# A change to a kernel

A Trainium2 kernel in raw Bass. Each change is traced through the code before it is run; then its result is given, and at the end why.

## The inputs

From the reference program:

~~~python
D_MODEL = 1024
BATCH = 1
SEQ = 512
DEPTH = 1
N_MIXERS = 2
MEM_LEN = 256
D_FF = 2752
LN_EPS = 1e-5
ALPHA = (2 * DEPTH) ** 0.25
BETA_INIT = (8 * DEPTH) ** -0.25
GDN_HEADS = 6
GDN_DK = 128
GDN_DV = 128
GDN_W = GDN_HEADS * GDN_DV
GDN_CONV = 4
GDN_CHUNK = 64
DSA_HEADS = 12
DSA_DH = 64
DSA_W = DSA_HEADS * DSA_DH
DSA_KV_RANK = 256
IDX_HEADS = 8
IDX_DIM = 64
TOPK_MAX = 256
Q_BLOCK = 128
MEM_HEADS = 4
MEM_DH = 64
MEM_W = MEM_HEADS * MEM_DH
GDN_IN = 4 * GDN_W + 2 * GDN_HEADS + MEM_W
DSA_IN = DSA_W + DSA_KV_RANK + IDX_HEADS * IDX_DIM + IDX_DIM + IDX_HEADS + MEM_W
MIX_OUT = GDN_W + MEM_W
kernel_name = "hybrid_gdn_dsa_macaron_deepnorm"
~~~

The reference program's inputs, by name, type and shape:

~~~text
x: float32 [1, 512, 1024]
mem: float32 [1, 256, 1024]
l0_ffn1_w_in: float32 [1024, 5504]
l0_ffn1_w_out: float32 [2752, 1024]
l0_ln1_g: float32 [1024]
l0_ln1_b: float32 [1024]
l0_w_in: float32 [1024, 3340]
l0_conv_w: float32 [4, 2304]
l0_a_log: float32 [6]
l0_dt_bias: float32 [6]
l0_onorm_g: float32 [128]
l0_w_mem_kv: float32 [1024, 512]
l0_w_o: float32 [1024, 1024]
l0_ln2_g: float32 [1024]
l0_ln2_b: float32 [1024]
l0_ffn2_w_in: float32 [1024, 5504]
l0_ffn2_w_out: float32 [2752, 1024]
l0_ln3_g: float32 [1024]
l0_ln3_b: float32 [1024]
l1_ffn1_w_in: float32 [1024, 5504]
l1_ffn1_w_out: float32 [2752, 1024]
l1_ln1_g: float32 [1024]
l1_ln1_b: float32 [1024]
l1_w_in: float32 [1024, 1864]
l1_kv_norm_g: float32 [256]
l1_w_uk: float32 [12, 64, 256]
l1_w_uv: float32 [12, 256, 64]
l1_kidx_ln_g: float32 [64]
l1_kidx_ln_b: float32 [64]
l1_w_mem_kv: float32 [1024, 512]
l1_w_o: float32 [1024, 1024]
l1_ln2_g: float32 [1024]
l1_ln2_b: float32 [1024]
l1_ffn2_w_in: float32 [1024, 5504]
l1_ffn2_w_out: float32 [2752, 1024]
l1_ln3_g: float32 [1024]
l1_ln3_b: float32 [1024]
~~~

## The kernel

This version passes the check below. Parts that the changes do not touch are left out, as marked.

~~~python
from contextlib import ExitStack
import concourse.bass as bass
from concourse import mybir
P = 128
T = 512
D = 1024
F = 2752
KC = D // P
TC = T // P
FC = F // P
FR = F - FC * P
NB_IN = 2 * FC + 1
NB_OUT = FC + 1
RING = 4
# ... lines 15 to 18 left out
HG = H // G
TAPS = 4
BASE = 32
# ... lines 22 to 24 left out
M = 256
MC = M // P
MDH = 64
NK, NQ, NV, NG = 0, H, 2 * H, 3 * H
# ... lines 29 to 37 left out
MIX = FFN1 + NB_IN + NB_OUT
# ... lines 39 to 42 left out
WO = QKV + 3 * H
FFN2 = WO + KC
def build(nc, a, out):
    with ExitStack() as ctx:
        def sb(name, shape, dt=F32):
            return ctx.enter_context(nc.sbuf_tensor(name, shape, dt))
        def sem(name):
            return ctx.enter_context(nc.semaphore(name))
        w_raw = sb("w_raw", [P, RING, D])
        w_hi = sb("w_hi", [P, RING, D], F32R)
        w_lo = sb("w_lo", [P, RING, D], F32R)
        xT_hi = sb("xT_hi", [P, KC, T], F32R)
        xT_lo = sb("xT_lo", [P, KC, T], F32R)
        ax = sb("ax", [P, TC, D])
# ... lines 57 to 62 left out
        stats = sb("stats", [P, TC, 2, 6])
        mv = sb("mv", [P, TC, 2])
        std = sb("std", [P, TC])
        rstd = sb("rstd", [P, TC])
        shift = sb("shift", [P, TC])
# ... lines 68 to 82 left out
        z = placed("z", 0, [P, TC, D])
# ... lines 84 to 86 left out
        h = placed("h", HREG, [P, FC + 1, T])
        h_hi = placed("h_hi", HREG + 45056, [P, RING, T], F32R)
        h_lo = placed("h_lo", HREG + 53248, [P, RING, T], F32R)
        silu_g = placed("silu_g", HREG + 61440, [P, 2, T])
        chan = placed("chan", HREG, [P, NC, T])
        qm = placed("qm", HREG + 49152, [P, 2, T])
        km = placed("km", HREG + 53248, [P, 2, M])
        vm = placed("vm", HREG + 55296, [P, MC, M])
        sq = placed("sq", HREG + 57344, [P, 2, T])
        prob = placed("prob", HREG + 61440, [P, 2 * HP, M])
        ba_rows = placed("ba_rows", HREG + 61440, [NBA, T])
        EXT = HREG + 65536
        mem_tok = placed("mem_tok", EXT, [P, MC, D])
# ... lines 100 to 119 left out
        GB = EXT + 9216
        ln_g = placed("ln_g", GB, [P, D])
        ln_b = placed("ln_b", GB + 4096, [P, D])
# ... lines 123 to 133 left out
        ps = ctx.enter_context(nc.psum_tensor("ps", [P, 8, T], F32))
        raw_loaded = [sem(f"raw_loaded{i}") for i in range(RING)]
        hi_ready = sem("hi_ready")
        lo_ready = sem("lo_ready")
        block_done = sem("block_done")
        silu_ready = sem("silu_ready")
        h_ready = sem("h_ready")
# ... lines 141 to 146 stand in the diff
        normed = sem("normed")
        gained = sem("gained")
        dve_step = sem("dve_step")
        x_loaded = [sem(f"x_loaded{m}") for m in range(TC)]
        small_loaded = sem("small_loaded")
# ... lines 152 to 157 stand in the diff
        xT_lo_ready = sem("xT_lo_ready")
        const_ready = sem("const_ready")
        out_stored = sem("out_stored")
        ba_split = sem("ba_split")
        conv_psum = sem("conv_psum")
        ba_done = sem("ba_done")
        ba_copied = sem("ba_copied")
# ... lines 165 to 246 left out
        def pair_bank(m):
            return ps[:, 2 * m:2 * m + 2, :].rearrange("p b t -> p (b t)")
# ... lines 249 to 277 left out
        def _(sp):
            def load(n, dst, src, i=0):
                if n >= RING:
                    sp.wait_ge(hi_ready, n - RING + 1 + RING * i)
                    sp.wait_ge(lo_ready, n - RING + 1 + RING * i)
                sp.dma_start(dst, src).then_inc(raw_loaded[n % RING], 16)
            def load_x(m):
                sp.dma_start(z[:, m, :], a["x"][0, m * P:(m + 1) * P, :]).then_inc(x_loaded[m], 16)
            def ffn_loads(base, w_in, w_out):
                in_cols = w_in.rearrange("(k p) c -> p k c", p=P)
                out_rows = w_out[0:FC * P, :].rearrange("(f p) d -> p f d", p=P)
                def gate_up(b, f, i=0):
                    for j in range(2):
                        n = base + b + j
                        load(n, by_k(n), in_cols[:, :, bass.ds(f * P + j * F, P)], i)
# ... lines 293 to 302 left out
                with sp.Fori(0, FC // 2 - 1) as i:
# ... lines 304 to 307 left out
                load(n, by_k(n, FR), in_cols[:, :, FC * P:F])
                sp.dma_start(w_raw[:, n % RING, :].rearrange("p (k c) -> p k c", k=KC)[:, :, FR:P],
                             in_cols[:, :, F + FC * P:2 * F]).then_inc(raw_loaded[n % RING], 16)
                n = base + NB_IN
                with sp.Fori(0, FC // RING) as i:
                    for j in range(RING):
                        load(n + j, w_raw[:, (n + j) % RING, :], out_rows[:, bass.ds(i * RING + j, 1), :], i)
                for f in range(FC // RING * RING, FC):
                    load(n + f, w_raw[:, (n + f) % RING, :], out_rows[:, f, :])
                load(n + FC, w_raw[0:FR, (n + FC) % RING, :], w_out[FC * P:F, :])
# ... lines 318 to 326 left out
            for c in range(3 * H):
                at = source_chunk(c) * P
                load(QKV + c, by_k(QKV + c), mix_cols[:, :, at:at + P])
                if c == 2 * H + 3:
                    sp.wait_ge(kk_copied, 3)
                    for b in range(NB):
                        rows = slice(b * BASE, (b + 1) * BASE)
                        sp.dma_start(kk_dram[:, b, :, :].rearrange("u i c -> i u c"), kk_units[rows, :, rows]).then_inc(kk_stored, 16)
                    sp.wait_ge(colT_ready, 1)
                    sp.dma_start(col_dram.rearrange("w u p -> u w p"), colT[:, :, :]).then_inc(col_stored, 16)
                    sp.wait_ge(kk_stored, 16 * NB)
                    sp.dma_start(block_a[:, :, :], kk_dram.rearrange("u b i c -> (u b) i c")).then_inc(blocks_loaded, 16)
                    sp.wait_ge(col_stored, 16)
                    sp.dma_start(block_cols[:, :, :], col_dram.rearrange("w u (b i) -> (u b) w i", b=NB)).then_inc(blocks_loaded, 16)
            o_rows = a["l0_w_o"].rearrange("(k p) d -> p k d", p=P)
            for k in range(KC):
                if k == RING + 1:
                    sp.wait_ge(solved, 1)
                    sp.dma_start(x_dram.rearrange("u b i c -> (u b) i c"), block_x[:, :, :]).then_inc(x_stored, 16)
                    sp.wait_ge(x_stored, 16)
                    for b in range(NB):
                        sp.dma_start(x_stack[b * BASE:(b + 1) * BASE, :, :], x_dram[:, b, :, :].rearrange("u i c -> i u c"))\
# ... lines 349 to 358 stand in the diff
            def step(ins):
                made[0] += 1
                ins.then_inc(const_ready, 1)
                pool.wait_ge(const_ready, made[0])
            step(pool.memset(ident[:, :], 0.0))
            step(pool.affine_select(out=ident[:, :], in_=ident[:, :], compare_op=ALU.not_equal, fill=1.0,
                                    base=0, pattern=[[-1, P]], channel_multiplier=1))
            step(pool.memset(eps[:, :], LN_EPS))
            step(pool.memset(ones[:, :], 1.0))
            pool.dma_start(ln_g[:, :], a["l0_ln1_g"].partition_broadcast(P)).then_inc(gb_loaded, 16)
            pool.dma_start(ln_b[:, :], a["l0_ln1_b"].partition_broadcast(P)).then_inc(gb_loaded, 16)
# ... lines 370 to 388 left out
                step(pool.affine_select(out=view, in_=view, compare_op=ALU.is_gt, fill=0.0, base=s,
                                        pattern=[[s, P // s], [0, s]], channel_multiplier=-1))
            for lev in range(LEVELS - 1, 0, -1):
                step(pool.tensor_tensor(level[:, lev, :], level[:, lev, :], level[:, lev - 1, :], ALU.subtract))
            step(pool.tensor_tensor(level[:, 1:, :], level[:, 1:, :],
                                    below[:, :].unsqueeze(1).to_broadcast([P, LEVELS - 1, P]), ALU.mult))
            def scale_residual(L):
# ... lines 396 to 414 stand in the diff
                pool.wait_ge(chan_ready, hh + 1)
                pool.tensor_scalar(chan[:, NG + hh, :], chan[:, NG + hh, :], onorm[:, 0:1], 1.0,
# ... lines 417 to 427 stand in the diff
                        pool.wait_ge(ssq_done, c - 1)
                    pool.tensor_tensor(sq[:, c % 2, :], chan[:, c, :], chan[:, c, :], ALU.mult).then_inc(sq_ready, 1)
                if c == 2 * RING + 1:
                    pool.wait_ge(kk_stored, 16 * NB)
                    pool.memset(block_x[:, :, :], 0.0).then_inc(identity_ready, 1)
                    pool.wait_ge(identity_ready, 1)
                    pool.memset(block_x[:, :, :].rearrange("p i c -> p (i c)")[:, 0:BASE * BASE:BASE + 1], 1.0)\
# ... lines 435 to 437 left out
            def part_of(t, lev):
                for g in range(G):
                    pool.wait_ge(a_ready, nth(t, g))
                    pool.tensor_tensor(part[g][lev % 2][:, :, :], amat[g][:, :, :], mask3(level[:, lev, :]),
                                       ALU.mult).then_inc(part_ready, 1)
            for t in range(TC):
                part_of(t, 1)
                part_of(t, 2)
                for g in range(G):
                    pool.wait_ge(egrow_ready, nth(t, g))
                    pool.tensor_tensor(qdec[g][:, :, :], qdec[g][:, :, :], group_tiles(NQ, g, t), ALU.mult).then_inc(qdec_ready, 1)
                for g in range(G):
                    pool.wait_ge(qk_ready, nth(t, g))
# ... lines 451 to 457 stand in the diff
        def _(act):
            def w_split_hi(n, i=0, rows=P):
                act.wait_ge(raw_loaded[n % RING], raw_count(n) + 16 * i)
                if n >= RING:
                    act.wait_ge(block_done, n - RING + 1 + RING * i)
                act.activation(w_hi[0:rows, n % RING, :], w_raw[0:rows, n % RING, :], ACT.Copy).then_inc(hi_ready, 1)
            def transposed_hi(L, m):
                act.wait_ge(xT_psum, TC * L + m + 1)
                act.activation(xT_hi[:, :, m * P:(m + 1) * P], by_tokens(m), ACT.Copy).then_inc(xT_hi_ready, 1)
            def ffn(base, hb):
                def silu(f, i=0, rows=P):
                    act.wait_ge(block_done, base + 2 * f + 1 + RING * i)
                    if f >= 2:
                        act.wait_ge(h_ready, hb + f - 1 + 2 * i)
                    act.activation(silu_g[0:rows, f % 2, :], ps[0:rows, 2 * (f % 2), :], ACT.Silu).then_inc(silu_ready, 1)
                def chunk(f, i=0):
                    silu(f, i)
                    w_split_hi(base + 2 * f + 4, i)
                    w_split_hi(base + 2 * f + 5, i)
                nb = base + NB_IN
                def out_hi(f, i=0, rows=P):
                    n = nb + f
                    w_split_hi(n, i, rows)
                    act.wait_ge(h_ready, hb + f + 1 + RING * i)
                    act.activation(h_hi[0:rows, n % RING, :], h_at(rows, f, i, RING), ACT.Copy).then_inc(h_hi_ready, 1)
# ... lines 483 to 489 left out
                w_split_hi(base + 2 * FC)
# ... lines 491 to 493 left out
                silu(FC, rows=FR)
                out_hi(2)
                out_hi(3)
                with act.Fori(0, FC // RING - 1) as i:
                    for j in range(RING):
                        out_hi(RING + j, i)
                for f in range(FC // RING * RING, FC):
# ... lines 501 to 512 stand in the diff
                    w_split_hi(n0)
# ... lines 514 to 530 stand in the diff
                transposed_hi(L, 3)
            act.wait_ge(const_ready, 3)
            boundary(0, FFN1)
            act.wait_ge(small_loaded, 16 * 5)
            act.activation(wba_hi[:, :, :], wba[:, :, :], ACT.Copy).then_inc(ba_split, 1)
            ffn(FFN1, 0)
            boundary(1, MIX)
            def mem_hi(c):
                act.wait_ge(mem_psum, c + 1)
                if c == 0:
                    act.wait_ge(ax_ready, 2 * TC)
                act.activation(memT_hi[:, :, c * P:(c + 1) * P], by_tokens(3), ACT.Copy).then_inc(memT_hi_ready, 1)
            def gate(c):
                act.wait_ge(block_done, GATE + c + 1)
                act.activation(chan[:, NG + c, :], ps[:, c if c < RING else c % 2, :], ACT.Silu).then_inc(chan_ready, 1)
                w_split_hi(GATE + c + RING)
            def channel(c):
                act.wait_ge(block_done, QKV + c + 1)
                act.activation(chan[:, c, :], ps[:, c % 2, :], ACT.Copy, scale=conv_w[:, TAPS - 1, c:c + 1]).then_inc(tap_ready, 1)
                if c == 3 * H - 1:
                    decays(0, 1)
                w_split_hi(QKV + c + RING)
                act.wait_ge(conv_done, c + 1)
                act.activation(chan[:, c, :], chan[:, c, :], ACT.Silu).then_inc(chan_ready, 1)
            def column(dst, src, func, need, scale=1.0):
                act.wait_ge(col_vec, need)
                act.activation(dst, src, func, scale=scale).then_inc(col_act, 1)
# ... lines 558 to 563 left out
            for j in range(HP):
                act.wait_ge(block_done, QM + j + 1)
                act.activation(qm[:, j, :], ps[:, j % 2, :], ACT.Copy).then_inc(chan_ready, 1)
                w_split_hi(QM + j + RING)
# ... lines 568 to 571 left out
            for j in range(2 * HP):
                act.wait_ge(block_done, KV + j + 1)
# ... lines 574 to 578 left out
                w_split_hi(KV + j + RING)
# ... lines 580 to 585 left out
            def copy_products(b):
                act.wait_ge(kkall_done, b + 1)
                if b == 0:
                    act.wait_ge(block_done, QKV)
                act.activation(kk_units[:, b * 2 * TC:(b + 1) * 2 * TC, :], by_tokens(2 if b == 1 else 3), ACT.Copy)\
                    .then_inc(kk_copied, 1)
            def attend(i):
                c = 2 + RING * i
                act.wait_ge(negmax_ready, i + 1)
                for e in range(2):
                    for hp in range(HP):
                        u = e * HP + hp
                        ins = act.activation(prob[:, u, :], ps[:, 4 + e, hp * M:(hp + 1) * M], ACT.Exp,
                                             bias=neg_max[:, 1, u:u + 1], scale=MDH ** -0.5, accum_out=prob_sum[:, u:u + 1])
                ins.then_inc(exp_ready, 1)
# ... lines 601 to 624 left out
            def decays(t, g):
# ... lines 626 to 629 left out
                for j in range(HG):
                    ins = act.activation(decay[g][:, j, :], bank3(g, 0)[:, j, :], ACT.Abs, bias=unit(NEGG, g * HG + j, t))
                ins.then_inc(dist_ready, 1)
                act.wait_ge(dist_ready, nth(t, g))
                act.activation(decay[g][:, :, :], decay[g][:, :, :], ACT.Exp, scale=-1.0).then_inc(decay_ready, 1)
# ... lines 635 to 640 left out
            def sum_squares(t):
                if t == 0:
                    act.wait_ge(cat_lo_ready, 1)
                for g in range(G):
                    act.wait_ge(o_ready, nth(t, g))
                    act.wait_ge(ss_ready, nth(t, g) - 1) if nth(t, g) > 1 else None
                    for j in range(HG):
                        ins = act.activation(squares[:, j, :], tile(NV + g * HG + j, t), ACT.Square,
                                             accum_out=unit(SS, g * HG + j, t))
                    ins.then_inc(ss_ready, 1)
            def heads_hi(j):
                for g in range(G):
                    hh = g * HG + j
                    act.wait_ge(oT_ready, j * G + g + 1)
                    act.activation(xT_hi[:, hh, 0:T - P], chan[:, NG + hh, 0:T - P], ACT.Copy).then_inc(cat_hi_ready, 1)
            for t in range(TC):
# ... lines 657 to 660 left out
                for g in range(G):
                    act.wait_ge(kq_done, nth(t, g))
                    for j in range(HG):
                        ins = act.activation(kdec[g][:, j, :], bank3(g, 3)[:, j, :], ACT.Copy, scale=unit(EDEC, g * HG + j, t))
                    ins.then_inc(kdec_ready, 1)
# ... lines 666 to 668 left out
                for lev in range(1, LEVELS):
# ... lines 670 to 672 left out
                    if lev == 1:
                        for g in range(G):
                            act.wait_ge(vT_done, nth(t, g))
                            for j in range(HG):
                                ins = act.activation(rhs[g][:, j, :], bank3(g, 0)[:, j, :], ACT.Copy, scale=unit(BR, g * HG + j, t))
                            ins.then_inc(vb_ready, 1)
# ... lines 679 to 698 left out
            for g in range(G):
                act.wait_ge(oT_ready, H + g + 1)
                act.activation(xT_hi[:, g * HG:(g + 1) * HG, T - P:T], group_tiles(NG, g, TC - 1), ACT.Copy).then_inc(cat_hi_ready, 1)
            for k in range(RING, KC):
                w_split_hi(WO + k)
            boundary(2, FFN2)
            ffn(FFN2, FC + 1)
            boundary(3, None)
        @block.vector
        def _(dve):
            steps = [0]
            def then_next(ins):
                steps[0] += 1
                ins.then_inc(dve_step, 1)
                dve.wait_ge(dve_step, steps[0])
            def w_split_lo(n, i=0, rows=P):
                dve.wait_ge(hi_ready, n + 1 + RING * i)
                dve.tensor_tensor(w_lo[0:rows, n % RING, :], w_raw[0:rows, n % RING, :],
                                  w_hi[0:rows, n % RING, :].bitcast(F32), ALU.subtract).then_inc(lo_ready, 1)
            def transposed_lo(L, m):
                dve.wait_ge(xT_hi_ready, TC * L + m + 1)
                dve.tensor_tensor(xT_lo[:, :, m * P:(m + 1) * P], by_tokens(m),
                                  xT_hi[:, :, m * P:(m + 1) * P].bitcast(F32), ALU.subtract).then_inc(xT_lo_ready, 1)
            def ffn(base, hb):
                def gated(f, i=0, rows=P):
                    dve.wait_ge(silu_ready, hb + f + 1 + 2 * i)
                    if rows == P:
                        dve.wait_ge(block_done, base + 2 * f + 2 + RING * i)
                        up = ps[:, 2 * (f % 2) + 1, :]
                    else:
                        up = ps[FR:P, 2 * (f % 2), :]
                    dve.tensor_tensor(h_at(rows, f, i, 2), silu_g[0:rows, f % 2, :], up, ALU.mult).then_inc(h_ready, 1)
                def chunk(f, i=0):
                    gated(f, i)
                    w_split_lo(base + 2 * f + 4, i)
                    w_split_lo(base + 2 * f + 5, i)
                nb = base + NB_IN
                def out_lo(f, i=0, rows=P):
                    n = nb + f
                    w_split_lo(n, i, rows)
                    dve.wait_ge(h_hi_ready, hb + f + 1 + RING * i)
                    dve.tensor_tensor(h_lo[0:rows, n % RING, :], h_at(rows, f, i, RING),
                                      h_hi[0:rows, n % RING, :].bitcast(F32), ALU.subtract).then_inc(h_lo_ready, 1)
# ... lines 742 to 748 left out
                w_split_lo(base + 2 * FC)
# ... lines 750 to 752 left out
                gated(FC, rows=FR)
                out_lo(2)
                out_lo(3)
                with dve.Fori(0, FC // RING - 1) as i:
                    for j in range(RING):
                        out_lo(RING + j, i)
                for f in range(FC // RING * RING, FC):
                    out_lo(f)
# ... lines 761 to 774 stand in the diff
                    then_next(dve.reciprocal(rstd[:, m:m + 1], std[:, m:m + 1]))
                    dve.tensor_scalar(shift[:, m:m + 1], mv[:, m, 0:1], rstd[:, m:m + 1], -1.0, ALU.mult, ALU.mult)\
# ... lines 777 to 815 stand in the diff
            ffn(FFN1, 0)
            boundary(1, MIX, 0.5)
            def mem_lo(c):
                dve.wait_ge(memT_hi_ready, c + 1)
                dve.tensor_tensor(memT_lo[:, :, c * P:(c + 1) * P], by_tokens(3),
                                  memT_hi[:, :, c * P:(c + 1) * P].bitcast(F32), ALU.subtract).then_inc(memT_lo_ready, 1)
            def conv(c):
                dve.wait_ge(tap_ready, c + 1)
                for s in range(1, TAPS):
                    if s > 1:
                        dve.wait_ge(conv_step, (TAPS - 2) * c + s - 1)
                    y = chan[:, c, s:T]
                    ins = dve.scalar_tensor_tensor(y, ps[:, c % 2, 0:T - s], conv_w[:, TAPS - 1 - s, c:c + 1], y, ALU.mult, ALU.add)
                    ins.then_inc(conv_step if s < TAPS - 1 else conv_done, 1)
            for c in range(3):
                w_split_lo(GATE + c + RING)
            mem_lo(0)
            w_split_lo(GATE + 3 + RING)
# ... lines 834 to 841 left out
            w_split_lo(GATE + 4 + RING)
            w_split_lo(GATE + 5 + RING)
# ... lines 844 to 847 left out
            then_next(dve.tensor_tensor(col_ht(GA), ba[:, 1], dt_bias[:, :].unsqueeze(2).to_broadcast([P, H, TC]), ALU.add))
            dve.scalar_tensor_tensor(col(AA), col(GA), -1.0, col(GA), ALU.mult, ALU.min).then_inc(col_vec, 1)
            w_split_lo(QM + RING)
            w_split_lo(QM + 1 + RING)
            dve.wait_ge(col_act, 3)
            dve.tensor_scalar(col(U1), col(EA), 1.0, None, ALU.add).then_inc(col_vec, 1)
            then_next(dve.tensor_scalar(col(EB1), col(EB), 1.0, None, ALU.add))
            then_next(dve.reciprocal(col(BETA), col(EB1)))
            dve.wait_ge(col_vec, 2)
            then_next(dve.scalar_tensor_tensor(col(CORR), col(U1), 1.0, col(EA), ALU.subtract, ALU.subtract))
            then_next(dve.reciprocal(col(RU), col(U1)))
            then_next(dve.tensor_tensor(col(CORR), col(CORR), col(RU), ALU.mult))
            w_split_lo(KV + RING)
            w_split_lo(KV + 1 + RING)
            dve.wait_ge(col_act, 4)
            then_next(dve.tensor_tensor(col(SP), col(LNU), col(CORR), ALU.subtract))
            then_next(dve.scalar_tensor_tensor(col(SP), col(GA), 0.0, col(SP), ALU.max, ALU.add))
            dve.scalar_tensor_tensor(col_ht(DEC), col_ht(SP), -1.0, a_log[:, :].unsqueeze(2).to_broadcast([P, H, TC]),
                                     ALU.mult, ALU.mult).then_inc(g_ready, 1)
            w_split_lo(KV + 2 + RING)
            dve.wait_ge(gcum_done, 1)
            dve.tensor_copy(col(GCUM), ps[:, 4, 64:64 + H * TC])
            then_next(dve.tensor_copy(col(GL), ps[:, 4, 96:96 + H * TC]))
            dve.tensor_scalar(col(NEGG), col(GCUM), -1.0, None, ALU.mult)
            dve.tensor_tensor(col(DGL), col(GL), col(GCUM), ALU.subtract).then_inc(gcol_ready, 1)
            w_split_lo(KV + 3 + RING)
            def substitute(first, last):
                for j in range(first, last):
# ... lines 876 to 880 left out
                    ins = dve.tensor_tensor(rest, rest, product, ALU.subtract)
                    if j < BASE - 2:
                        then_next(ins)
                    else:
                        ins.then_inc(solved, 1)
            def system(t, g):
                dve.wait_ge(kk_done, nth(t, g))
                dve.wait_ge(decay_ready, nth(t, g))
                for j in range(HG):
                    ins = dve.scalar_tensor_tensor(amat[g][:, j, :], bank3(g, 1)[:, j, :], unit(BR2, g * HG + j, t),
                                                   decay[g][:, j, :], ALU.mult, ALU.mult)
                ins.then_inc(a_ready, 1)
            def attend(i):
# ... lines 894 to 896 left out
                dve.tensor_scalar(neg_max[:, 1, :], neg_max[:, 0, :], -(MDH ** -0.5), None, ALU.mult).then_inc(negmax_ready, 1)
                if i == 2:
# ... lines 899 to 901 left out
                    dve.tensor_tensor(block_decay[:, :, :], gc.unsqueeze(2).to_broadcast(shape),
                                                        gc.unsqueeze(1).to_broadcast(shape), ALU.subtract).then_inc(block_dist, 1)
# ... lines 904 to 908 left out
                dve.tensor_tensor(prob[:, :, :], prob[:, :, :], prob_sum[:, :].unsqueeze(2).to_broadcast([P, 2 * HP, M]),
                                  ALU.mult).then_inc(prob_ready, 1)
# ... lines 911 to 921 left out
                if i == 1:
# ... lines 923 to 925 left out
                    dve.tensor_tensor(col(BR2), col(BETA), col(R2), ALU.mult).then_inc(col_vec, 1)
                if i == 3:
                    dve.wait_ge(ssq_done, 2 * H)
                    dve.tensor_scalar(col(EPSQ), ssq[:, U:2 * U], 1e-6, LN_EPS * P, ALU.add, ALU.mult).then_inc(ssq_read, 1)
                    dve.wait_ge(col_act, 8)
                    dve.tensor_tensor(col(BR), col(BETA), col(RR), ALU.mult)
                    dve.scalar_tensor_tensor(col(NBG), col(BR2), -1.0, col(EG), ALU.mult, ALU.mult).then_inc(col_vec, 1)
# ... lines 933 to 951 left out
            def new_state(t, g):
                dve.wait_ge(supd_done, nth(t, g))
                dve.wait_ge(o_done, nth(t, g))
                if t == 0:
                    ins = dve.tensor_copy(state[:, g * HG:(g + 1) * HG, :], bank3(g, 2))
                else:
                    for j in range(HG):
                        ins = dve.scalar_tensor_tensor(state[:, g * HG + j, :], state[:, g * HG + j, :], unit(EGL, g * HG + j, t),
                                                       bank3(g, 2)[:, j, :], ALU.mult, ALU.add)
                ins.then_inc(state_ready, 1)
# ... lines 962 to 984 left out
            def gate_heads(j):
                for g in range(G):
# ... lines 987 to 989 left out
                    dve.tensor_tensor(chan[:, NG + hh, 0:T - P], chan[:, NG + hh, 0:T - P], bank(g, spare), ALU.mult).then_inc(oT_ready, 1)
            def heads_lo(j):
                for g in range(G):
                    hh = g * HG + j
                    dve.wait_ge(cat_hi_ready, j * G + g + 2)
                    dve.tensor_tensor(xT_lo[:, hh, 0:T - P], chan[:, NG + hh, 0:T - P], xT_hi[:, hh, 0:T - P].bitcast(F32),
                                      ALU.subtract).then_inc(cat_lo_ready, 1)
            assert (TC - 1) == HG
            for t in range(TC):
# ... lines 999 to 1007 left out
                for g in range(G):
                    dve.wait_ge(kq_done, nth(t, g))
                    dve.tensor_tensor(qk[g][:, :, :], bank3(g, 2), decay[g][:, :, :], ALU.mult).then_inc(qk_ready, 1)
                if t == 0:
                    dve.wait_ge(cat_hi_ready, 1)
                    dve.tensor_tensor(xT_lo[:, H:KC, :], qm[:, :, :], xT_hi[:, H:KC, :].bitcast(F32), ALU.subtract)\
                        .then_inc(cat_lo_ready, 1)
                for lev in range(1, LEVELS):
                    for g in range(G):
                        dve.wait_ge(double_done, nth_level(t, g, lev, 1))
                        ins = dve.tensor_tensor(invT[g][:, :, :], invT[g][:, :, :], bank3(g, 2), ALU.subtract)
                        if lev < LEVELS - 1:
                            ins = dve.tensor_tensor(inv[g][:, :, :], inv[g][:, :, :], bank3(g, 3), ALU.subtract)
                        ins.then_inc(inv_ready, 1)
                    if lev == 1 and t:
                        for g in range(G):
                            dve.wait_ge(ks_done, nth(t - 1, g))
                            for j in range(HG):
                                ins = dve.scalar_tensor_tensor(rhs[g][:, j, :], bank3(g, 0)[:, j, :], unit(NBG, g * HG + j, t),
                                                               rhs[g][:, j, :], ALU.mult, ALU.add)
                            ins.then_inc(rhs_ready, 1)
# ... lines 1029 to 1037 left out
            for g in range(G):
                dve.wait_ge(oT_done, H + g + 1)
                dve.tensor_tensor(group_tiles(NG, g, TC - 1), group_tiles(NG, g, TC - 1), by_tokens(3)[:, g * RING:g * RING + HG, :],
                                  ALU.mult).then_inc(oT_ready, 1)
            for g in range(G):
                dve.wait_ge(cat_hi_ready, H + g + 2)
                dve.tensor_tensor(xT_lo[:, g * HG:(g + 1) * HG, T - P:T], group_tiles(NG, g, TC - 1),
                                  xT_hi[:, g * HG:(g + 1) * HG, T - P:T].bitcast(F32), ALU.subtract).then_inc(cat_lo_ready, 1)
            dve.wait_ge(lo_ready, WO + RING)
            for k in range(RING, KC):
                w_split_lo(WO + k)
            boundary(2, FFN2, 1.0)
            ffn(FFN2, FC + 1)
            boundary(3, None, 0.5)
        @block.tensor
        def _(pe):
            def transposes(L, m):
# ... lines 1055 to 1057 left out
            def split_mms(dst, w, x, first=True, last=True):
                pe.matmul(dst, w[0], x[0], start=first, stop=False)
                pe.matmul(dst, w[0], x[1], start=False, stop=False)
                return pe.matmul(dst, w[1], x[0], start=False, stop=last)
            def block_ready(n, i=0):
                pe.wait_ge(hi_ready, n + 1 + RING * i)
                pe.wait_ge(lo_ready, n + 1 + RING * i)
            def project(n, bank, i=0, part=None):
                block_ready(n, i)
                s = n % RING
                ts = slice(0, T) if part is None else slice(part * T // 2, (part + 1) * T // 2)
                for k in range(KC):
                    ks = slice(k * P, (k + 1) * P)
                    mm = split_mms(ps[:, bank, ts], (w_hi[:, s, ks], w_lo[:, s, ks]), (xT_hi[:, k, ts], xT_lo[:, k, ts]),
# ... lines 1072 to 1105 stand in the diff
                    turn(1)
                    fin(3, every[2:])
                else:
                    turn(0)
                    turn(1)
                pe.wait_ge(xT_lo_ready, TC * L + 2)
                project(n0, 0, part=0)
                turn(2)
                for j in range(1, RING):
                    project(n0 + j, j, part=0)
                turn(3)
                pe.wait_ge(xT_lo_ready, TC * L + 4)
                for j in range(RING):
                    project(n0 + j, j, part=1)
            def ffn(base, hb):
# ... lines 1121 to 1133 left out
                nb = base + NB_IN
                def acts(f, rows=P):
                    s = (nb + f) % RING
                    return h_hi[0:rows, s, :], h_lo[0:rows, s, :]
                def out_block(f, i=0):
                    block_ready(nb + f, i)
                    pe.wait_ge(h_lo_ready, hb + f + 1 + RING * i)
                    for m in ((2, 3, 0, 1) if f == 0 else range(TC)):
                        if f == 0 and m < 2:
                            pe.wait_ge(h_ready, hb + FC + m)
                        mm = out_mms(nb + f, m, acts(f), f == 0, False)
                    mm.then_inc(block_done, 1)
                for f in range(RING):
                    out_block(f)
                with pe.Fori(0, FC // RING - 2) as i:
                    for j in range(RING):
                        out_block(RING + j, i)
# ... lines 1151 to 1163 stand in the diff
            fin = ffn(FFN1, 0)
            boundary(1, fin, MIX)
            def mem_transposes(c):
                if c == 0:
                    pe.wait_ge(mem_loaded, 16)
                else:
                    pe.wait_ge(memT_lo_ready, c)
# ... lines 1171 to 1179 left out
            def block_to_bank(c):
                if c < QKV - MIX + 2:
                    pe.wait_ge(chan_ready, c - 1)
                else:
                    pe.wait_ge(conv_done, c - 1 - (QKV - MIX))
                project(MIX + c, c % 2)
# ... lines 1186 to 1202 left out
            for j in range(HP):
                block_to_bank(QM - MIX + j)
            pe.wait_ge(memT_lo_ready, 2)
            for j in range(2 * HP):
                n = KV + j
                b = j % 2
                pe.wait_ge(chan_ready, n - MIX - 1)
                block_ready(n)
                s = n % RING
                if j < HP:
                    for k in range(KC):
                        ks = slice(k * P, (k + 1) * P)
                        mm = split_mms(ps[:, b, 0:M], (w_hi[:, s, ks], w_lo[:, s, ks]),
                                       (memT_hi[:, k, :], memT_lo[:, k, :]), k == 0, k == KC - 1)
                else:
                    for c in range(MC):
                        for k in range(KC):
                            ks, cs = slice(k * P, (k + 1) * P), slice(c * P, (c + 1) * P)
                            mm = split_mms(ps[:, b, cs], (memT_hi[:, k, cs], memT_lo[:, k, cs]),
                                           (w_hi[:, s, ks], w_lo[:, s, ks]), k == 0, k == KC - 1)
                mm.then_inc(block_done, 1)
# ... lines 1224 to 1230 left out
            def products(b, bank0):
                pe.wait_ge(chan_ready, QKV - MIX + 2 * b + 2)
# ... lines 1233 to 1236 left out
            def attend(i):
# ... lines 1238 to 1240 left out
                for hp in range(HP):
                    for e in range(2):
                        rows = slice(e * MDH, (e + 1) * MDH)
# ... lines 1244 to 1320 left out
            for t in range(TC):
# ... lines 1322 to 1326 left out
                for g in range(G):
                    pe.wait_ge(decay_ready, nth(t, g))
                    pe.wait_ge(egrow_ready, nth(t, g))
                    if t == 0:
                        pe.wait_ge(chan_ready, WO - MIX)
# ... lines 1332 to 1393 left out
            def project_out(m, blocks):
                for k in blocks:
# ... lines 1396 to 1398 left out
                    if m == TC - 1:
                        mm.then_inc(block_done, 1)
# ... lines 1401 to 1418 left out
            fin = ffn(FFN2, FC + 1)
# ... lines 1420 to 1437 left out
~~~

## The check

Each version is built for the chip and then run in the instruction-level simulator with its race detector on. The run must end, and the outputs must be finite and agree with the reference within bounds. A version can fail by a data race, a semaphore race, a deadlock, NaN or inf, wrong values, a read of memory that it has not written, or a refusal by the build. The simulator fills memory that was never written with NaN and refuses most reads of bytes that still belong to an earlier tile. The race detector takes semaphore waits and drains, with what follows from them, as order. Queue order serves between TensorE's matmuls and transposes, except in the row-tile case below; on another engine it does not order a compute instruction's write after an earlier compute instruction's read, whatever the distance. It also counts as data races, when nothing orders them, two engines on one PSUM bank and 32-partition quadrant, reads included; two matmuls from different row tiles of one tiling mode into one bank and quadrant; and two Pool instructions in which different Q7 cores both read or both write the same 16 partitions, the cores being counted from each operand's start partition. A wait on an engine's compute instruction covers its earlier compute instructions. Most reads of SBUF or PSUM bytes last written under another tensor's name are refused, padding included.

## Change 1, to the kernel above

~~~diff
--- before.py
+++ after.py
@@ -141,6 +141,7 @@
         h_hi_ready = sem("h_hi_ready")
         h_lo_ready = sem("h_lo_ready")
         acc_done = sem("acc_done")
+        half_done = sem("half_done")
         stats_ready = sem("stats_ready")
         std_ready = sem("std_ready")
         norm_cols = sem("norm_cols")
@@ -152,6 +153,7 @@
         mem_loaded = sem("mem_loaded")
         gb_loaded = sem("gb_loaded")
         xtok_ready = sem("xtok_ready")
+        xlast_ready = sem("xlast_ready")
         ax_ready = sem("ax_ready")
         xT_psum = sem("xT_psum")
         xT_hi_ready = sem("xT_hi_ready")
@@ -349,10 +351,14 @@
                             .then_inc(x_loaded_back, 16)
                 load(WO + k, w_raw[:, (WO + k) % RING, :], o_rows[:, out_chunk(k), :])
             ffn_loads(FFN2, a["l0_ffn2_w_in"], a["l0_ffn2_w_out"])
-            for m in range(TC):
-                sp.wait_ge(xtok_ready, 2 * TC + m + 1)
+            for m in range(TC - 1):
+                sp.wait_ge(xtok_ready, 2 * (TC - 1) + m + 1)
                 sp.dma_start(out[0, m * P:(m + 1) * P, :], z[:, m, :]).then_inc(out_stored, 16)
-            sp.wait_ge(out_stored, 16 * TC)
+            for half in range(2):
+                sp.wait_ge(xlast_ready, 3 + half)
+                ds = slice(half * T, (half + 1) * T)
+                sp.dma_start(out[0, T - P:T, ds], z[:, TC - 1, ds]).then_inc(out_stored, 16)
+            sp.wait_ge(out_stored, 16 * (TC + 1))
         @block.gpsimd
         def _(pool):
             made = [0]
@@ -396,19 +402,33 @@
                 for m in range(TC):
                     if L == 0:
                         pool.wait_ge(x_loaded[m], 16)
+                    elif m < TC - 1:
+                        pool.wait_ge(xtok_ready, (TC - 1) * (L - 1) + m + 1)
                     else:
-                        pool.wait_ge(xtok_ready, TC * (L - 1) + m + 1)
+                        pool.wait_ge(xlast_ready, L)
                     pool.tensor_scalar(ax[:, m, :], z[:, m, :], ALPHA, 1.0, ALU.mult, ALU.mult).then_inc(ax_ready, 1)
-            def add_bias(L):
-                for m in range(TC):
-                    pool.wait_ge(gained, TC * (L - 1) + m + 1)
+            def w_split_lo(n):
+                pool.wait_ge(hi_ready, n + 1)
+                pool.tensor_tensor(w_lo[:, n % RING, :], w_raw[:, n % RING, :], w_hi[:, n % RING, :].bitcast(F32),
+                                   ALU.subtract).then_inc(lo_ready, 1)
+            def boundary(L, n0):
+                def add_bias(m):
+                    pool.wait_ge(gained, (TC - 1) * (L - 1) + m + 1)
                     pool.tensor_tensor(z[:, m, :], z[:, m, :], ln_b[:, :], ALU.add).then_inc(xtok_ready, 1)
+                add_bias(0)
+                add_bias(1)
+                pool.wait_ge(lo_ready, n0)
+                w_split_lo(n0)
+                add_bias(2)
+                for j in range(1, RING):
+                    w_split_lo(n0 + j)
             def load_gb(L, g, b):
-                pool.wait_ge(xtok_ready, TC * L)
+                pool.wait_ge(xtok_ready, (TC - 1) * L)
+                pool.wait_ge(xlast_ready, L)
                 pool.dma_start(ln_g[:, :], g.partition_broadcast(P)).then_inc(gb_loaded, 16)
                 pool.dma_start(ln_b[:, :], b.partition_broadcast(P)).then_inc(gb_loaded, 16)
             scale_residual(0)
-            add_bias(1)
+            boundary(1, MIX)
             scale_residual(1)
             pool.wait_ge(small_loaded, 16 * 5)
             for hh in range(H):
@@ -417,11 +437,9 @@
                                    ALU.mult, ALU.mult).then_inc(gate_ready, 1)
             for c in range(3 * H):
                 n = QKV + c + RING
-                pool.wait_ge(hi_ready, n + 1)
                 if c == 0:
                     pool.wait_ge(lo_ready, n)
-                pool.tensor_tensor(w_lo[:, n % RING, :], w_raw[:, n % RING, :], w_hi[:, n % RING, :].bitcast(F32),
-                                   ALU.subtract).then_inc(lo_ready, 1)
+                w_split_lo(n)
                 if c < 2 * H:
                     pool.wait_ge(chan_ready, QKV - MIX + c + 1)
                     if c >= 2:
@@ -451,7 +469,7 @@
                     pool.tensor_tensor(qk[g][:, :, :], qk[g][:, :, :], mask3(tri[:, :]), ALU.mult).then_inc(qk_masked, 1)
             pool.wait_ge(inv_ready, nth_level(TC - 1, G - 1, 0, 0))
             load_gb(1, a["l0_ln2_g"], a["l0_ln2_b"])
-            add_bias(2)
+            boundary(2, FFN2)
             scale_residual(2)
             load_gb(2, a["l0_ln3_g"], a["l0_ln3_b"])
         @block.scalar
@@ -501,12 +519,14 @@
                     out_hi(f)
                 out_hi(FC, rows=FR)
             def boundary(L, n0):
-                def norm(m):
+                def norm(m, halves=1):
                     act.wait_ge(stats_ready, TC * (L - 1) + m + 1)
                     act.activation(std[:, m:m + 1], mv[:, m, 1:2], ACT.Sqrt, bias=eps[:, :]).then_inc(std_ready, 1)
                     act.wait_ge(norm_cols, TC * (L - 1) + m + 1)
-                    act.activation(z[:, m, :], z[:, m, :], ACT.Identity, bias=shift[:, m:m + 1], scale=rstd[:, m:m + 1])\
-                        .then_inc(normed, 1)
+                    for half in range(halves):
+                        ds = slice(half * D // halves, (half + 1) * D // halves)
+                        act.activation(z[:, m, ds], z[:, m, ds], ACT.Identity, bias=shift[:, m:m + 1], scale=rstd[:, m:m + 1])\
+                            .then_inc(normed, 1)
                 if L == 0:
                     transposed_hi(0, 0)
                     transposed_hi(0, 1)
@@ -514,17 +534,21 @@
                     w_split_hi(n0 + 1)
                 elif n0 is None:
                     for m in range(TC):
-                        norm(m)
+                        norm(m, 2 if m == TC - 1 else 1)
                     return
                 else:
                     norm(0)
                     norm(1)
                     transposed_hi(L, 0)
+                    w_split_hi(n0)
                     norm(2)
                     transposed_hi(L, 1)
-                    w_split_hi(n0)
+                    for j in range(1, RING):
+                        w_split_hi(n0 + j)
                     norm(3)
-                    w_split_hi(n0 + 1)
+                    transposed_hi(L, 2)
+                    transposed_hi(L, 3)
+                    return
                 transposed_hi(L, 2)
                 w_split_hi(n0 + 2)
                 w_split_hi(n0 + 3)
@@ -761,14 +785,20 @@
                 out_lo(FC, rows=FR)
             def boundary(L, n0, factor=1.0):
                 last = n0 is None
-                def moments(m):
+                def residual(m, half=None):
                     if m < TC - 1:
                         dve.wait_ge(acc_done, (TC - 1) * (L - 1) + m + 1)
+                    elif half == 0:
+                        dve.wait_ge(half_done, 1)
                     else:
                         dve.wait_ge(block_done, (FFN1 + NB_IN + NB_OUT, FFN2, FFN2 + NB_IN + NB_OUT)[L - 1])
-                    then_next(dve.scalar_tensor_tensor(z[:, m, :], pair_bank(m), factor, ax[:, m, :], ALU.mult, ALU.add))
+                    ds = slice(0, D) if half is None else slice(half * T, (half + 1) * T)
+                    then_next(dve.scalar_tensor_tensor(z[:, m, ds], pair_bank(m)[:, ds], factor, ax[:, m, ds], ALU.mult, ALU.add))
+                def moments(m):
                     dve.bn_stats(stats[:, m, 0, :], z[:, m, 0:D // 2])
                     then_next(dve.bn_stats(stats[:, m, 1, :], z[:, m, D // 2:D]))
+                    aggregate(m)
+                def aggregate(m):
                     dve.bn_aggr(mv[:, m, :], stats[:, m, :, :].rearrange("p a s -> p (a s)")).then_inc(stats_ready, 1)
                 def columns(m):
                     dve.wait_ge(std_ready, TC * (L - 1) + m + 1)
@@ -777,39 +807,55 @@
                         .then_inc(norm_cols, 1)
                 def gain(m):
                     dve.wait_ge(normed, TC * (L - 1) + m + 1)
-                    ins = dve.tensor_tensor(z[:, m, :], z[:, m, :], ln_g[:, :], ALU.mult)
-                    if last:
-                        then_next(ins)
-                        dve.tensor_tensor(z[:, m, :], z[:, m, :], ln_b[:, :], ALU.add).then_inc(xtok_ready, 1)
-                    else:
-                        ins.then_inc(gained, 1)
-                if L:
-                    dve.wait_ge(gb_loaded, 32 * L)
-                    dve.wait_ge(ax_ready, TC * L)
-                    for m in range(TC - 1):
-                        moments(m)
-                        columns(m)
-                        gain(m)
-                        if m and not last:
-                            transposed_lo(L, m - 1)
-                    if not last:
-                        w_split_lo(n0)
-                    moments(3)
-                    columns(3)
-                    if not last:
-                        w_split_lo(n0 + 1)
-                    gain(3)
-                    if last:
-                        return
-                else:
+                    dve.tensor_tensor(z[:, m, :], z[:, m, :], ln_g[:, :], ALU.mult).then_inc(gained, 1)
+                def gain_and_bias(m, half=None):
+                    ds = slice(0, D) if half is None else slice(half * T, (half + 1) * T)
+                    dve.wait_ge(normed, TC * (L - 1) + m + 1 + (half or 0))
+                    then_next(dve.tensor_tensor(z[:, m, ds], z[:, m, ds], ln_g[:, ds], ALU.mult))
+                    dve.tensor_tensor(z[:, m, ds], z[:, m, ds], ln_b[:, ds], ALU.add)\
+                        .then_inc(xtok_ready if m < TC - 1 else xlast_ready, 1)
+                if L == 0:
                     transposed_lo(0, 0)
                     transposed_lo(0, 1)
                     w_split_lo(n0)
                     w_split_lo(n0 + 1)
-                transposed_lo(L, 2)
-                w_split_lo(n0 + 2)
-                w_split_lo(n0 + 3)
-                transposed_lo(L, 3)
+                    transposed_lo(L, 2)
+                    w_split_lo(n0 + 2)
+                    w_split_lo(n0 + 3)
+                    transposed_lo(L, 3)
+                    return
+                dve.wait_ge(gb_loaded, 32 * L)
+                dve.wait_ge(ax_ready, TC * L)
+                for m in range(TC - 1):
+                    residual(m)
+                    if m and not last:
+                        gain(m - 1)
+                    elif m:
+                        gain_and_bias(m - 1)
+                    moments(m)
+                    if m == 2 and not last:
+                        transposed_lo(L, 0)
+                    columns(m)
+                if last:
+                    gain_and_bias(2)
+                    for half in range(2):
+                        residual(3, half)
+                        ins = dve.bn_stats(stats[:, 3, half, :], z[:, 3, half * T:(half + 1) * T])
+                    then_next(ins)
+                    aggregate(3)
+                    columns(3)
+                    gain_and_bias(3, 0)
+                    gain_and_bias(3, 1)
+                else:
+                    gain(2)
+                    transposed_lo(L, 1)
+                    residual(3)
+                    moments(3)
+                    columns(3)
+                    gain_and_bias(3)
+                    transposed_lo(L, 2)
+                    transposed_lo(L, 3)
+                    dve.wait_ge(lo_ready, n0 + RING)
             boundary(0, FFN1)
             dve.wait_ge(ba_split, 1)
             dve.tensor_tensor(wba_lo[:, :, :], wba[:, :, :], wba_hi[:, :, :].bitcast(F32), ALU.subtract).then_inc(ba_split, 1)
@@ -1072,34 +1118,44 @@
                                    k == 0, k == KC - 1)
                 if part != 0:
                     mm.then_inc(block_done, 1)
-            def out_mms(n, m, acts, first, last, rows=P):
+            def out_mms(n, m, acts, first, last, rows=P, banks=(0, 1)):
                 s = n % RING
                 hi, lo = acts
                 for x, w in ((hi, w_hi), (hi, w_lo), (lo, w_hi)):
-                    for b in range(2):
+                    for b in banks:
                         mm = pe.matmul(ps[:, 2 * m + b, :], x[:, m * P:(m + 1) * P], w[0:rows, s, b * T:(b + 1) * T],
                                        start=first and x is hi and w is w_hi, stop=last and x is lo)
                 return mm
-            def finish(n0, m, blocks, acts, rows_last=P):
-                for b in blocks:
-                    lastb = b == RING - 1
-                    if m == 0:
-                        block_ready(n0 + b)
-                    mm = out_mms(n0 + b, m, acts(b), False, lastb, rows_last if lastb else P)
-                    if m == TC - 1:
-                        mm.then_inc(block_done, 1)
-                    elif lastb:
-                        mm.then_inc(acc_done, 1)
+            def finish(n0, m, blocks, acts, rows_last=P, by_bank=False):
+                for banks in ((0,), (1,)) if by_bank else ((0, 1),):
+                    for b in blocks:
+                        lastb = b == RING - 1
+                        if m == 0:
+                            block_ready(n0 + b)
+                        mm = out_mms(n0 + b, m, acts(b), False, lastb, rows_last if lastb else P, banks)
+                        if m < TC - 1:
+                            if lastb:
+                                mm.then_inc(acc_done, 1)
+                        elif banks == (0,):
+                            if lastb:
+                                mm.then_inc(half_done, 1)
+                        else:
+                            mm.then_inc(block_done, 1)
             def boundary(L, fin, n0):
                 def turn(m):
-                    pe.wait_ge(xtok_ready, TC * (L - 1) + m + 1) if L else pe.wait_ge(x_loaded[m], 16)
+                    if L == 0:
+                        pe.wait_ge(x_loaded[m], 16)
+                    elif m < TC - 1:
+                        pe.wait_ge(xtok_ready, (TC - 1) * (L - 1) + m + 1)
+                    else:
+                        pe.wait_ge(xlast_ready, L)
                     transposes(L, m)
                 every = range(RING)
                 if L:
                     for m in range(3):
                         fin(m, every)
                     if n0 is None:
-                        fin(3, every)
+                        fin(3, every, True)
                         return
                     turn(0)
                     fin(3, every[:2])
@@ -1151,13 +1207,13 @@
                 for f in range(RING * (FC // RING - 1), FC + 1 - RING):
                     out_block(f)
                 f0 = FC + 1 - RING
-                def fin(m, blocks):
+                def fin(m, blocks, by_bank=False):
                     if m == 0:
                         pe.wait_ge(h_lo_ready, hb + FC)
                         finish(nb + f0, m, blocks[:3], lambda b: acts(f0 + b))
                         pe.wait_ge(h_lo_ready, hb + FC + 1)
                         blocks = blocks[3:]
-                    finish(nb + f0, m, blocks, lambda b: acts(f0 + b, P if f0 + b < FC else FR), FR)
+                    finish(nb + f0, m, blocks, lambda b: acts(f0 + b, P if f0 + b < FC else FR), FR, by_bank)
                 return fin
             pe.wait_ge(const_ready, 2)
             boundary(0, None, FFN1)
~~~

### Trace

1. The hunks in order.
   - Semaphores `half_done` and `xlast_ready` are added.
   - SP tail: three whole stores on `xtok_ready` 7..9, two half stores of `z[:, 3, ds]` on `xlast_ready` 3 and 4, total 16*5.
   - Pool: `scale_residual` waits and `load_gb` waits are recounted. `boundary(L, n0)` replaces `add_bias(L)`: three biases and four `w_lo` splits. The QKV loop calls the new `w_split_lo`.
   - ACT: `norm` in halves for the last tile; weight splits and transposes reordered.
   - DVE: `residual`, `aggregate` and `gain_and_bias` appear; the boundary is reordered; weight splits for L=1,2 leave DVE.
   - PE: `out_mms` takes `banks`, `finish` takes `by_bank`, and `turn` waits on two semaphores.

2. Do the `xtok_ready` counts agree? Pool increments three times in L=1 (1..3) and L=2 (4..6), and DVE three times in L=3 (7..9). PE and Pool wait `(TC-1)*(L-1)+m+1`, which gives 1..3 and 4..6; SP waits `2*(TC-1)+m+1`, 7..9. DVE's L=3 increments follow `gb_loaded` 96, whose loads Pool issues after `xtok_ready` 6, so the two engines' increments are ordered. `xlast_ready` is 1, 2, then 3 and 4, all from DVE. `gained` is three per layer, matching Pool's `(TC-1)*(L-1)+m+1`.

3. `normed` is 4, 4, then 3+2. In L=3 `gain_and_bias(3,0)` waits 8+3+1+0=12 and half 1 waits 13, because `(half or 0)` adds 0 or 1. ACT's half activations cover 0:512 and 512:1024, so DVE on half 0 touches none of the bytes ACT is writing.

4. Can increments of `lo_ready` from Pool and DVE mix? Pool waits `lo_ready` n0, meaning every earlier block is split, before its own n0+1..n0+4. DVE ends with `dve.wait_ge(lo_ready, n0 + RING)` before any later split. For L=2, n0=FFN2=WO+KC, and DVE issues WO+4..WO+7 before entering its boundary, so the count is reachable. The two writers hand over cleanly both ways.

5. Is Pool's write of `w_lo[n % RING]` ordered after PE's reads of block n-4? Pool waits `hi_ready` n+1; ACT's `w_split_hi(n)` first waits `block_done` n-3, and PE puts that on block n-4's m=3 matmul, after the m=0..2 uses in queue order. `w_raw` and `w_hi` stay until read: SP's load of n+4 waits `lo_ready` n+1, and ACT's next `w_hi` waits a `block_done` that needs `lo_ready`.

6. Deadlock, L=1 by hand.
   - DVE: residual 0, moments 0, columns 0 (ACT `norm(0)` gives std 1), residual 1, gain 0, moments 1, columns 1, residual 2, gain 1, moments 2, then `transposed_lo(1,0)`.
   - That last needs ACT `transposed_hi(1,0)` after `norm(1)`, which needs PE `turn(0)` on `xtok_ready` 1. Pool gives it from gain 0. Present.
   - ACT then meets `w_split_hi(n0)`, needing `block_done` n0-3: PE supplies it in `fin(3, every[:2])`, right after `turn(0)`. PE needs nothing from `norm(2)` there.
   - `norm(2)` and `columns(2)` exchange std 3 and norm_cols 3.
   - Pool after `add_bias(1)` waits `lo_ready` n0 and `hi_ready` n0+1, both upstream of `norm(2)`, then biases tile 2 on gain 2.

7. Second half of the same boundary. PE `turn(1)` needs `xtok_ready` 2, and then `fin(3, every[2:])` gives `block_done` n0-1 and n0. ACT's `w_split_hi(n0+1..n0+3)` need n0-2, n0-1, n0. `norm(3)` follows; DVE's `residual(3)` waits `block_done` n0. PE `project(n0,0)` needs `xT_lo_ready` 4L+2 and `lo_ready` n0+1; `turn(2)` needs `xtok_ready` 3; projections 1..3 need Pool's remaining splits, which need only ACT. `turn(3)` needs `xlast_ready` L, which DVE reaches with no wait on those projections. No cycle appears. L=2 uses the same order with a `fin` of two arguments, though its boundary call is left out.

8. PSUM in the boundary. `transposes` of tile m use its pair 2m, 2m+1, going by `by_tokens(m)` (definition left out). Pair m's residual read precedes turn m through normed, gained or `xlast_ready`, and the bias. Projections into banks 0..3 follow both `transposed_lo` 0 and 1 through `xT_lo_ready` 4L+2. The Trainium skill's PSUM page has engines kept apart by bank and quadrant, and each access pair here uses other banks or is joined by a wait.

9. The by-bank finish in L=3: could DVE read a bank PE writes? `for banks in ((0,), (1,))` runs all four blocks on bank 6, then all four on bank 7. The b=3 matmul of bank 6 increments `half_done`, once in the whole run. `residual(3,0)` reads `pair_bank(3)[:, 0:512]`, exactly bank 6, while PE works in bank 7. Half 1 waits the full `block_done`. `start` is False throughout; the accumulated terms per bank are the same, so the sums are kept. Blocks increment `block_done` only on bank 7, four times, which matches the final constant. In non-split calls `banks == (0, 1)` goes to the `else` and increments as before.

10. DVE hazards of its own. Same-engine order alone is not enough: the VectorE page of the Trainium skill reports stale reads without a semaphore. `residual` ends in `then_next` before `bn_stats`. In the last tile both `bn_stats` are covered by `then_next(ins)` before `aggregate(3)`, since a wait on the later one covers the earlier. `columns` waits `std_ready`, which ACT raises after `stats_ready`, so `mv` is visible. The gain waits `normed`, after `bn_stats` read z. `gain_and_bias` separates its two in-place operations with `then_next`.

11. Buffers `ln_g`, `ln_b`, `ax`. `load_gb(L)` waits both `xtok_ready` 3L and `xlast_ready` L, covering DVE's new read of `ln_b` for tile 3 as well as the gains, reached through `gained`. `ax[:, m]` is rewritten after `xtok_ready` or `xlast_ready`, both later than the residual that read it. `residual` overwrites z after `ax_ready` 4L. Later tensors over the GB bytes are in left-out lines, but DVE's last `transposed_lo(L,3)` follows PE's `turn(3)` and thus those reads.

12. xT reuse in L=2: `transposed_hi(2,0)` rewrites tokens 0..127 after `turn(0)`, hence after `project_out(0)`; the later `fin(3)` concerns tile 3, whose columns wait for `turn(3)`. The operand choices are legal: Pool touches only SBUF, and every new DVE operation has at most one PSUM input.

13. Weighing: no count, order or shape failed. The riskiest new access is DVE's read of bank 6 while PE fills bank 7, closed by `dve.wait_ge(half_done, 1)`; next is the Pool/DVE sharing of `lo_ready`, closed by the waits at n0 and n0+RING. The remaining doubt is in left-out lines. The forecast is a pass.

Verdict before the run: it passes the check (chance of passing: 88 in 100).

### Result

The version passed the check.

## Why change 1 passed

A near version failed with a semaphore race:

~~~text
SemaphoreRace: DVE (I-2055) increments semaphore 126:xtok_ready from 3 to 4 and is not ordered after PE (I-3878)'s wait for it >= 3, which can be met by Pool (I-569) (incremented it to 3) and also by this update: on hardware the wait may pass after either.
~~~

From that version to this one (the hunks that bear on the fault; 3 others are left out):

~~~diff
--- before.py
+++ after.py
@@ -154,4 +154,5 @@
         gb_loaded = sem("gb_loaded")
         xtok_ready = sem("xtok_ready")
+        xlast_ready = sem("xlast_ready")
         ax_ready = sem("ax_ready")
         xT_psum = sem("xT_psum")
@@ -809,5 +813,6 @@
                     dve.wait_ge(normed, TC * (L - 1) + m + 1 + (half or 0))
                     then_next(dve.tensor_tensor(z[:, m, ds], z[:, m, ds], ln_g[:, ds], ALU.mult))
-                    dve.tensor_tensor(z[:, m, ds], z[:, m, ds], ln_b[:, ds], ALU.add).then_inc(xtok_ready, 1)
+                    dve.tensor_tensor(z[:, m, ds], z[:, m, ds], ln_b[:, ds], ALU.add)\
+                        .then_inc(xtok_ready if m < TC - 1 else xlast_ready, 1)
                 if L == 0:
                     transposed_lo(0, 0)
@@ -1139,5 +1144,10 @@
             def boundary(L, fin, n0):
                 def turn(m):
-                    pe.wait_ge(xtok_ready, TC * (L - 1) + m + 1) if L else pe.wait_ge(x_loaded[m], 16)
+                    if L == 0:
+                        pe.wait_ge(x_loaded[m], 16)
+                    elif m < TC - 1:
+                        pe.wait_ge(xtok_ready, (TC - 1) * (L - 1) + m + 1)
+                    else:
+                        pe.wait_ge(xlast_ready, L)
                     transposes(L, m)
                 every = range(RING)
~~~

The easiest place to break was the token count after tile 3 moved its bias to DVE. In each of the first two boundaries Pool adds the bias for tiles 0 to 2, while DVE does tile 3 in `gain_and_bias(3)`. The line that keeps the counts apart is `.then_inc(xtok_ready if m < TC - 1 else xlast_ready, 1)`, with `pe.wait_ge(xlast_ready, L)` in `turn`.

The near version let DVE also increment `xtok_ready`. At L=1 Pool brings it to 3 and DVE to 4. PE's wait for at least 3 is the one in `turn(2)`: the near version's `TC * (L - 1) + m + 1` gives 3 at L=1 and m=2. DVE's increment needs `gain(2)`, then `residual(3)` on `block_done` n0, which PE supplies in `fin(3, every[2:])`, before `turn(2)`. So nothing orders it after PE's wait, and no printed wait orders it after Pool's third bias. That is the race reported between DVE I-2055, PE I-3878 and Pool I-569. If DVE came first, PE could transpose tile 2 before its bias; that is not run.

The deciding rule behind the message: an increment that can also meet a wait must be ordered after it, or after the increments that the wait counted. Now Pool alone raises `xtok_ready` to 6. DVE's 7 to 9 follow `gb_loaded` 96, whose last loads Pool issues after 6.

On a chip. No chip run of this version is shown, and a pass in the simulator leaves that open.

The trace in hindsight. Step 2 decided it: Pool alone gives `xtok_ready` 1 to 6, DVE 7 to 9 behind `gb_loaded` 96, and `xlast_ready` is "all from DVE". It checked counts and the L=3 handover, but never asked why tile 3 needs its own semaphore at L=1; step 13 ranks other accesses instead.

Step 7 is false in "need only ACT": Pool's splits n0+1 to n0+3 queue behind `add_bias(2)`, which waits `gained` 3L from DVE. No cycle results, since `turn(2)` already needs that bias.

Steps 8, 11 and 12 lean on left-out lines: `by_tokens`, later tensors over the GB bytes, and `project_out` with the L=2 boundary call. The pass settles these for the simulator only.

To carry over. When part of a semaphore's increments moves to another engine, check for each wait whether the new engine's increment can arrive both before that wait and before the old engine's increment that the wait counts; matching totals do not settle it.
